# A change to a kernel

A Trainium2 kernel in raw Bass. Each change is traced through the code before it is run; then its result is given, and at the end why.

## The inputs

From the reference program:

~~~python
D_MODEL = 1024
BATCH = 1
SEQ = 512
DEPTH = 2
GRID_W = 64
CTX_LEN = 256
N_MIXERS = 2
GLA_HEADS = 4
GLA_DK = D_MODEL // 2
GLA_DV = D_MODEL
GLA_HEAD_K = GLA_DK // GLA_HEADS
GLA_HEAD_V = GLA_DV // GLA_HEADS
GLA_GATE_RANK = 16
GLA_TAU = 16.0
GLA_CHUNK = 64
LRU_WIDTH = D_MODEL
LRU_BLOCKS = 4
LRU_BLOCK = LRU_WIDTH // LRU_BLOCKS
LRU_C = 8.0
CONV_W = 4
CONV_LEFT = 2
FFN_HIDDEN = -(-8 * D_MODEL // (3 * 256)) * 256
EPS = 1e-6
kernel_name = "hybrid_gla_rglru_prefix_dit"
_drawn_inputs = setup_inputs
def setup_inputs(seed: int = 0) -> dict:
    key = jax.random.key(seed)
    ks = list(jax.random.split(key, 32))
    n_gla = (DEPTH + 1) // 2
    n_lru = DEPTH // 2
    D = D_MODEL
    nrm = lambda k, shape, s: jax.random.normal(k, shape, jnp.float32) * s
    u_a = jax.random.uniform(ks[21], (n_lru, 2, LRU_WIDTH), jnp.float32, 0.9, 0.999)
    s_root = u_a ** (1.0 / LRU_C)
    return {
        'x': nrm(ks[0], (BATCH, SEQ, D), 1.0),
        'c': nrm(ks[1], (BATCH, D), 1.0),
        'ctx': nrm(ks[2], (BATCH, CTX_LEN, D), 1.0),
        'c_ctx': nrm(ks[3], (D,), 1.0),
        'norm_mix_g': 1.0 + nrm(ks[4], (DEPTH, D), 0.1),
        'norm_ffn_g': 1.0 + nrm(ks[5], (DEPTH, D), 0.1),
        'w_mod': nrm(ks[6], (DEPTH, D, 6 * D), D ** -0.5),
        'b_mod': nrm(ks[7], (DEPTH, 6 * D), 0.02),
        'gla_w_in': nrm(ks[8], (n_gla, D, 2 * GLA_DK + 2 * GLA_DV), D ** -0.5),
        'gla_gate_w1': nrm(ks[9], (n_gla, 2, D, GLA_GATE_RANK), D ** -0.5),
        'gla_gate_w2': nrm(ks[10], (n_gla, 2, GLA_GATE_RANK, GLA_DK), GLA_GATE_RANK ** -0.5),
        'gla_gate_b': nrm(ks[11], (n_gla, 2, GLA_DK), 0.5),
        'gla_head_norm_g': 1.0 + nrm(ks[12], (n_gla, GLA_HEAD_V), 0.1),
        'gla_w_out': nrm(ks[13], (n_gla, GLA_DV, D), GLA_DV ** -0.5),
        'lru_w_in': nrm(ks[14], (n_lru, D, 2 * LRU_WIDTH), D ** -0.5),
        'lru_conv_w': nrm(ks[15], (n_lru, CONV_W, LRU_WIDTH), CONV_W ** -0.5),
        'lru_conv_b': nrm(ks[16], (n_lru, LRU_WIDTH), 0.02),
        'lru_gate_a_w': nrm(ks[17], (n_lru, 2, LRU_BLOCKS, LRU_BLOCK, LRU_BLOCK), LRU_BLOCK ** -0.5),
        'lru_gate_a_b': nrm(ks[18], (n_lru, 2, LRU_WIDTH), 0.1),
        'lru_gate_x_w': nrm(ks[19], (n_lru, 2, LRU_BLOCKS, LRU_BLOCK, LRU_BLOCK), LRU_BLOCK ** -0.5),
        'lru_gate_x_b': nrm(ks[20], (n_lru, 2, LRU_WIDTH), 0.1),
        'lru_lambda': jnp.log(s_root) - jnp.log1p(-s_root),
        'lru_w_out': nrm(ks[22], (n_lru, LRU_WIDTH, D), LRU_WIDTH ** -0.5),
        'ffn_w1': nrm(ks[23], (DEPTH, D, FFN_HIDDEN), D ** -0.5),
        'ffn_w3': nrm(ks[24], (DEPTH, D, FFN_HIDDEN), D ** -0.5),
        'ffn_w2': nrm(ks[25], (DEPTH, FFN_HIDDEN, D), FFN_HIDDEN ** -0.5),
        'final_norm_g': 1.0 + nrm(ks[26], (D,), 0.1),
    }
def setup_inputs(seed=0):
    import zlib
    import numpy as np
    out = dict(_drawn_inputs(seed))
    spreads = {}
    factors = {'lru_gate_a_b': 4.921}
    for name, (base, spread) in spreads.items():
        noise = np.random.default_rng([zlib.crc32(name.encode()), seed]).standard_normal(out[name].shape)
        drawn = base * np.exp(spread * noise) if base else spread * noise
        out[name] = __import__('jax').numpy.asarray(drawn.astype(out[name].dtype))
    for name, factor in factors.items():
        out[name] = (out[name] * factor).astype(out[name].dtype)
    return out
~~~

## The kernel

This version passes the check below. Parts that the changes do not touch are left out, as marked.

~~~python
# ... lines 1 to 3 stand in the diff
P = 128
F32 = mybir.dt.float32
F32R = mybir.dt.float32r
BF16 = mybir.dt.bfloat16
I32 = mybir.dt.int32
ALU = mybir.AluOpType
ACT = mybir.ActivationFunctionType
LAT, CTX = 512, 256
TOK = LAT + CTX
D = 1024
KT = D // P
HEADS = 4
# ... lines 16 to 22 left out
ROWS = LAT // GRID_W
# ... lines 24 to 31 left out
BLOCKS = 4
def duo_table():
    begun = [("turn", i) for i in range(4)] + [("stat", 0), "tlow"]
    ended = list(begun)
# ... lines 36 to 38 left out
    for h in range(HEADS):
# ... lines 40 to 42 left out
        add(("qk", h), ("v", h), ("kt", h))
# ... lines 44 to 48 left out
    add(("o", HEADS - 1))
    begun += [("out", 0, 0), ("ot", HEADS - 1)]
    ended += [("ot", HEADS - 1), ("out", 0, 0)]
    add(*[("out", 0, n) for n in range(1, 4)])
    def ffn(layer):
        for part, (first, n) in enumerate(FFN_PARTS):
            for i in range(first // 2, (first + n) // 2):
                add(("w1", layer, i), ("w3", layer, i))
            add(*[("w2", layer, part, i) for i in range(4)])
    add(("stat", 1))
    ffn(0)
    add(("stat", 2), ("lu", 0), ("lu", 1))
    for n in range(BLOCKS):
        add(*[("lg", n, g) for g in range(4)])
        if n < BLOCKS - 2:
            add(("lu", n + 2))
        elif n == BLOCKS - 2:
            add(("ly", BLOCKS - 1))
# ... lines 67 to 69 left out
    slots, used, table = {}, [0, 0], {}
# ... lines 71 to 73 left out
    for name in begun:
        table[name] = (slots[name], used[slots[name]], ended.index(name))
        used[slots[name]] += 1
    assert len(begun) == len(ended) == len(table)
    return table
def chunk_table():
    names = ["gate1"]
    for h in range(HEADS):
        names += [("qk", h), ("v", h), ("g", h)]
    names += [("out", 0, n) for n in range(4)]
    def ffn(layer):
        out = []
        for part, (first, n) in enumerate(FFN_PARTS):
            for i in range(first // 2, (first + n) // 2):
                out += [("w1", layer, i), ("w3", layer, i)]
            out += [("w2", layer, part, i) for i in range(4)]
        return out
    names += ffn(0) + [("lu", 0), ("lu", 1)]
    for n in range(BLOCKS - 1):
        names += [("lg", n), ("ly", n), ("lu", n + 2) if n < BLOCKS - 2 else ("ly", BLOCKS - 1)]
    names.append(("lg", BLOCKS - 1))
    names += [("out", 1, n) for n in range(4)] + ffn(1)
    return {name: i for i, name in enumerate(names)}
# ... lines 97 to 103 stand in the diff
V_BMOD, V_NMIX, V_NFFN = 0, 96, 112
V_C, V_GB, V_HN, V_CW, V_CB, V_BA, V_BX, V_LAM, V_END = 0, 16, 24, 26, 58, 66, 82, 98, 114
class Steps:
    def __init__(self, eng, sem):
        self.eng, self.sem, self.k = eng, sem, 0
    def mark(self, ins):
        ins.then_inc(self.sem, 1)
        self.k += 1
    def wait(self):
        self.eng.wait_ge(self.sem, self.k)
# ... lines 114 to 116 left out
def build(nc, x, c, ctx_in, c_ctx, norm_mix_g, norm_ffn_g, w_mod, b_mod, gla_w_in, gla_gate_w1, gla_gate_w2,
# ... lines 118 to 120 left out
    with es:
# ... lines 122 to 127 left out
        def place(name, shape, dt, offset):
            return nc.alloc_sbuf_tensor_at(name, shape, dt, offset=offset)
        KB = 1024
        X_AT, A_AT, H_AT = region(24 * KB), region(48 * KB), region(48 * KB)
        W_AT, M_AT, T_AT = region(48 * KB), region(8 * KB), region(24 * KB)
# ... lines 133 to 136 left out
            return place(name, shape, dt, region(n))
        xres = place("xres", [P, KT, TOK], F32, X_AT)
        a_hi = place("a_hi", [P, KT, TOK], F32R, A_AT)
# ... lines 140 to 148 stand in the diff
        mod_first = [place("mod_first0", [P, 8, D], F32, H_AT), place("mod_first1", [P, 8, D], F32, A_AT)]
        vec_rows = place("vec_rows", [P, 2, P], F32, A_AT + 32 * KB)
        x_rows = place("x_rows", [P, TT, D], F32, T_AT)
        sq = [place(f"sq{b}", [P, 2, TOK], F32, T_AT + 6 * KB * b) for b in range(2)]
        sqsum = place("sqsum", [P, TOK], F32, T_AT + 12 * KB)
        rdiag = place("rdiag", [P, TT, P], F32, T_AT + 15 * KB)
        normed = [place(f"normed{b}", [P, TOK], F32, T_AT + 18 * KB + 3 * KB * b) for b in range(2)]
        o_all = place("o_all", [P, 8, TOK], F32, H_AT)
        t_low = place("t_low", [64, TOK], F32, H_AT + 18 * KB)
        gate2 = place("gate2", [64, 2, P], F32, H_AT + 22 * KB)
        states = place("states", [P, 22, 256], F32, H_AT + 24 * KB)
        k_end = place("k_end", [P, 2, TOK], F32, H_AT + (24 + 16) * KB)
        q_dec = place("q_dec", [P, 2, TOK], F32, T_AT)
        k_inv = place("k_inv", [P, 2, TOK], F32, T_AT + 6 * KB)
        att = place("att", [P, 12, P], F32, T_AT + 6 * KB)
        zg = place("zg", [P, 2, TOK], F32, T_AT + 12 * KB)
        k_tok = place("k_tok", [P, 12, P], F32, T_AT + 12 * KB)
        bcum = place("bcum", [P, 2, TOK], F32, T_AT + 18 * KB)
        v_tok = place("v_tok", [P, TT, 256], F32, T_AT + 18 * KB)
        o_tok = place("o_tok", [P, TT, 256], F32, H_AT + 24 * KB)
        gate = place("gate", [P, 2, TOK], F32, T_AT)
        hid = place("hid", [P, 2, TOK], F32, T_AT + 6 * KB)
# ... lines 171 to 173 left out
        lru_y = place("lru_y", [P, 2, LAT], F32, H_AT + 16 * KB)
        gates_r = place("gates_r", [P, 4, 2, TOK], F32, H_AT + 20 * KB)
        u_hi = place("u_hi", [P, 2, TOK], F32R, M_AT)
        u_lo0 = place("u_lo0", [P, TOK], F32R, H_AT + 44 * KB)
        u_lo1 = [place("u_lo1_lat", [P, LAT], F32R, M_AT + 6 * KB),
                 place("u_lo1_ctx", [P, CTX], F32R, H_AT + 47 * KB)]
        scan_h = [place(f"scan_h{b}", [P, 2, TOK], F32, T_AT + 6 * KB * b) for b in range(2)]
        u_pad = place("u_pad", [P, 2, UW + 4], F32, T_AT + 12 * KB)
        last_y = place("last_y", [P, 2, LAT], F32, T_AT + 12 * KB)
        UP_END = T_AT + 12 * KB + 2 * 4 * (UW + 4)
        u_conv = place("u_conv", [P, 2, UW], F32, -(-UP_END // 32) * 32)
        assert UP_END + 32 + 8 * UW <= T_AT + 24 * KB + 1024
        a_squares = [xres[:, 3 * t:3 * t + 3, LAT:TOK] for t in range(2)]
        final_g = place("final_g", [P, D], F32, M_AT)
        y_rows = [place(f"y_rows{b}", [P, D], F32, T_AT + 4 * KB * b) for b in range(4)]
        y_junk = place("y_junk", [P, D], F32, T_AT + 16 * KB)
# ... lines 190 to 207 left out
        duo_psum = [es.enter_context(nc.psum_tensor(f"duo{b}", [P, 3, 512], F32)) for b in range(2)]
        vec_psum = es.enter_context(nc.psum_tensor("vec_psum", [P, 512], F32))
        mod_psum = es.enter_context(nc.psum_tensor("mod_psum", [P, 512], F32))
        def sem(name):
            return es.enter_context(nc.semaphore(name))
        consts_made, pads_made, pick_made = sem("consts_made"), sem("pads_made"), sem("pick_made")
# ... lines 214 to 220 stand in the diff
                                                      sem("mod_ready"))
        gate2_zeroed, gate2_loaded = sem("gate2_zeroed"), sem("gate2_loaded")
        duo_done = sem("duo_done")
        duo_moved = [sem(f"duo_moved{b}") for b in range(2)]
        act_step, dve_step = sem("act_step"), sem("dve_step")
        token_summed, rooted, diag_ready = sem("token_summed"), sem("rooted"), sem("diag_ready")
        squared, summed, scaled, hi_split, a_ready = (sem("squared"), sem("summed"), sem("scaled"),
                                                      sem("hi_split"), sem("a_ready"))
        z_logged, cum_ready, exps_ready = sem("z_logged"), sem("cum_ready"), sem("exps_ready")
        o_scale_ready, gated = sem("o_scale_ready"), sem("gated")
        hid_ready, att_ready = sem("hid_ready"), sem("att_ready")
        scans_added, fifth_state = sem("scans_added"), sem("fifth_state")
        early_hi, early_split = sem("early_hi"), sem("early_split")
        conv_done, u_ready, a_sq, factor, root, scanned, lruc_ready = (
            sem("conv_done"), sem("u_ready"), sem("a_sq"), sem("factor"), sem("root"), sem("scanned"),
            sem("lruc_ready"))
        u_rounded, swept = sem("u_rounded"), sem("swept")
        y_done, y_moved = sem("y_done"), sem("y_moved")
        y_rooted, final_g_loaded, stored = sem("y_rooted"), sem("final_g_loaded"), sem("stored")
# ... lines 240 to 245 stand in the diff
            return duo(name)[:].rearrange("p b n -> p (b n)")
        def state_psum(name, s):
            bank, half = (2, s - 4) if s > 3 else (s % 2, s // 2)
            return duo(name)[:, bank, half * 256:half * 256 + 256]
        def wait_done(eng, name):
            eng.wait_ge(duo_done, DUO[name][2] + 1)
# ... lines 252 to 257 left out
        TURNED = slice(256, 272)
        A_READY = {key: KT * n - (6 if n > 4 else 0) for key, n in A_ORDER.items()}
        block = es.enter_context(nc.Block())
        @block.sync
# ... lines 262 to 273 stand in the diff
            def mod_pieces(s, *pieces):
                v = w_mod[s // 6].rearrange("(k p) n -> p k n", p=P)
                for p in pieces:
                    sp.wait_ge(mod_used, 8 * (s - SEC_HEAD) + p + 1)
                    sp.dma_start(mod_ring[p % 2][:], v[:, :, bass.ds((s % 6) * D + p * P, P)]).then_inc(
                        mod_loaded[p % 2], 16)
            def rows(dst, src):
                sp.dma_start(dst, src).then_inc(vec_loaded, 16)
            r0, r1 = vec_rows[:, 0], vec_rows[:, 1]
            rows(r0[V_BMOD:V_BMOD + 96], b_mod.rearrange("l (m p) -> (l m) p", p=P))
            rows(r0[V_NMIX:V_NMIX + 16], norm_mix_g.rearrange("l (m p) -> (l m) p", p=P))
            rows(r0[V_NFFN:V_NFFN + 16], norm_ffn_g.rearrange("l (m p) -> (l m) p", p=P))
            rows(r1[V_C:V_C + 8], c.rearrange("b (m p) -> (b m) p", p=P))
            rows(r1[V_C + 8:V_C + 16], c_ctx.rearrange("(m p) -> m p", p=P))
            rows(r1[V_GB:V_GB + 8], gla_gate_b.rearrange("j d (m p) -> (j d m) p", p=P))
            rows(r1[V_HN:V_HN + 2], gla_head_norm_g.rearrange("j (m p) -> (j m) p", p=P))
            rows(r1[V_CW:V_CW + 32], lru_conv_w.rearrange("j w (m p) -> (j w m) p", p=P))
            rows(r1[V_CB:V_CB + 8], lru_conv_b.rearrange("j (m p) -> (j m) p", p=P))
            rows(r1[V_BA:V_BA + 16], lru_gate_a_b.rearrange("j d (m p) -> (j d m) p", p=P))
            rows(r1[V_BX:V_BX + 16], lru_gate_x_b.rearrange("j d (m p) -> (j d m) p", p=P))
            rows(r1[V_LAM:V_LAM + 16], lru_lambda.rearrange("j d (m p) -> (j d m) p", p=P))
            def first_section(b):
                sec = SEC_FIRST[b]
                for k in range(0, KT, 2):
                    sp.dma_start(mod_first[b][:, k:k + 2], w_mod[0].rearrange("(k p) n -> p k n", p=P)[
                        :, k:k + 2, sec * D:(sec + 1) * D]).then_inc(first_loaded[b][k // 2], 16)
            first_section(0)
            sp.dma_start(x_rows[:, 0:4], x[0].rearrange("(t p) n -> p t n", p=P)).then_inc(x_loaded, 16)
            sp.dma_start(x_rows[:, 4:6], ctx_in[0].rearrange("(t p) n -> p t n", p=P)).then_inc(x_loaded, 16)
            first_section(1)
            sp.wait_ge(pads_made, 1)
            g1 = gla_gate_w1[0].rearrange("d (k p) r -> d p k r", p=P)
# ... lines 306 to 312 stand in the diff
                columns(("v", h), gla_w_in[0], 2 * LAT + 256 * h)
            def g_load(h):
                columns(("g", h), gla_w_in[0], 2 * LAT + D + 256 * h)
            def gate2_load(h):
                for d in range(2):
                    sp.dma_start(gate2[32 * d:32 * d + RANK, d], gla_gate_w2[0, d, :, bass.ds(h * P, P)]
# ... lines 319 to 321 left out
            sp.wait_ge(gate2_zeroed, 1)
            gate2_load(0)
            g_load(0)
            for h in range(HEADS):
                s = SEC_HEAD + h
                if h < HEADS - 1:
                    wait_done(sp, ("gate", h))
# ... lines 329 to 333 left out
                if h < HEADS - 1:
# ... lines 335 to 338 left out
                if h < HEADS - 1:
# ... lines 340 to 345 left out
            def ffn_loads(layer):
                for part, (first, n) in enumerate(FFN_PARTS):
# ... lines 348 to 351 left out
                    w2 = ffn_w2[layer, first * P:(first + n) * P]
                    for i in range(4):
                        columns(("w2", layer, part, i), w2, 256 * i, rows=n)
                        if layer == 0 and i == 0:
                            j = 2 * (first + n) + 2
# ... lines 357 to 363 stand in the diff
            columns(("lu", 1), lru_w_in[0], D + 256)
            for n in range(BLOCKS - 1):
                gate_columns(n)
                columns(("ly", n), lru_w_in[0], 256 * n)
                if n < BLOCKS - 2:
                    columns(("lu", n + 2), lru_w_in[0], D + 256 * (n + 2))
            columns(("ly", BLOCKS - 1), lru_w_in[0], 256 * (BLOCKS - 1))
            gate_columns(BLOCKS - 1)
# ... lines 372 to 374 left out
            wait_done(sp, ("lg", BLOCKS - 1, 3))
            sp.dma_start(final_g[:], final_norm_g.partition_broadcast(P)).then_inc(final_g_loaded, 16)
            y_dram = out[0].rearrange("(t p) n -> t p n", p=P)
            for t in range(4):
                wait_moved(sp, ("fin", t))
                sp.dma_start(y_dram[t], y_rows[t][:]).then_inc(stored, 16)
            sp.wait_ge(stored, 64)
        @block.gpsimd
        def _(pool):
            pool.memset(raw[0][:, :, 0:P], 0.0).then_inc(pads_made, 1)
# ... lines 385 to 397 left out
            pool.affine_select(out=mask[:, 1], in_=mask[:, 1], compare_op=ALU.is_ge, fill=0.0, base=0,
                               pattern=[[-1, P]], channel_multiplier=1).then_inc(pads_made, 1)
            pool.wait_ge(pads_made, 3)
# ... lines 401 to 409 stand in the diff
            for ch in range(1, CH[("out", 1, 1)]):
                low(ch)
            wait_done(pool, ("ly", BLOCKS - 1))
# ... lines 413 to 419 left out
            for ch in range(CH[("out", 1, 1)], len(CH)):
                low(ch)
        @block.tensor
        def _(pe):
            def duo_wait(name):
                slot, use, _ = DUO[name]
                if use:
                    pe.wait_ge(duo_moved[slot], use)
            def done(ins):
# ... lines 429 to 439 stand in the diff
                    opens = k == 0 and (begin is None or begin or part == 0)
                    pe.matmul(tile_out(ps, t, part, n), wh, act_hi[:, k, s:s + n], start=opens, stop=False,
                              skip_group_check=True)
                for part, s, n in parts:
                    pe.matmul(tile_out(ps, t, part, n), wh, act_lo[:, k, s:s + n], start=False, stop=False,
                              skip_group_check=True)
                for part, s, n in parts:
                    mm = pe.matmul(tile_out(ps, t, part, n), wl, act_hi[:, k, s:s + n], start=False, stop=last,
                                   skip_group_check=True)
                return mm
            def tile_rows(chunk, name, parts, act_hi, act_lo, ks, rows=8, ready=None):
                for k in ks:
                    if ready is not None:
                        ready(k)
                    for t in range(2):
                        mm = tile_row(chunk, name, parts, act_hi, act_lo, rows, k, t, begin=t == 0)
                return mm
            def tile_pair(chunk, name, parts, act_hi, act_lo, rows=8, ready=None, cols=(0, 1), k0=0):
                chunk_wait(chunk)
                duo_wait(name)
                if ready is not None and len(cols) == 2:
                    done(tile_rows(chunk, name, parts, act_hi, act_lo, range(rows), rows, ready))
                    return
                for t in cols:
                    for k in range(rows):
                        if ready is not None:
                            ready(k)
                        mm = tile_row(chunk, name, parts, act_hi, act_lo, rows, k, t, k0)
# ... lines 468 to 501 left out
            def token_sums(n, parts):
# ... lines 503 to 505 left out
                for t in range((parts[-1][1] + parts[-1][2]) // P):
                    mm = pe.matmul(duo(q)[:, 1, 2 * t:2 * t + 2], sqsum[:, t * P:(t + 1) * P], ones[:, 0:2], start=True,
                                   stop=True, skip_group_check=True)
                mm.then_inc(token_summed, 1)
            def spread(n, parts):
                q = ("stat", n)
                pe.wait_ge(diag_ready, n + 1)
                for part, s, w in parts:
                    mm = pe.matmul(tile_out(duo(q), 0, part, w), ones[:],
# ... lines 515 to 520 left out
            def first_section(b, between=None):
                if b:
                    pe.wait_ge(mod_ready, b)
                for k in range(KT):
                    if between is not None and k == KT - 2:
# ... lines 526 to 529 left out
                    for n, ps in enumerate((mod_psum, vec_psum)):
                        mm = pe.matmul(ps[g:g + 32, :], cs[:, k], mod_first[b][:, k, n * 512:(n + 1) * 512], start=k < 4,
# ... lines 532 to 545 left out
            for i in range(4):
                q = ("turn", i)
                duo_wait(q)
                for t in range(2):
                    f = 2 * i + t
                    for tau in range(TT):
                        dst = (duo(q)[:, t, tau * P:(tau + 1) * P] if tau < 4
                               else duo(q)[:, 2, t * CTX + (tau - 4) * P:t * CTX + (tau - 3) * P])
                        mm = pe.transpose(dst, x_rows[:, tau, f * P:(f + 1) * P], ident[:])
                mm.then_inc(duo_done, 1)
            first_section(1, lambda: token_sums(0, BOTH))
            tile_pair("gate1", "tlow", BOTH, a_hi, a_lo, ready=a_wait(("prep", 0, 0)), cols=(0,))
            wait_moved(pe, "tlow")
            def gate_matmuls(h):
# ... lines 560 to 562 left out
                for d in range(2):
                    for part, s, n in BOTH:
                        mm = pe.matmul(tile_out(duo(q), d, part, n), gate2[:, d], t_low[:, s:s + n], start=True,
                                       stop=True, skip_group_check=True)
                done(mm)
            def v_matmuls(h):
# ... lines 569 to 575 stand in the diff
                        ah, al = a_hi[:, k, tau * P:(tau + 1) * P], a_lo[:, k, tau * P:(tau + 1) * P]
                        pe.matmul(dst, ah, hi[:, k], start=k == 0, stop=False, skip_group_check=True)
                        pe.matmul(dst, ah, lo[:, k], start=False, stop=False, skip_group_check=True)
                        mm = pe.matmul(dst, al, hi[:, k], start=False, stop=k == KT - 1, skip_group_check=True)
                done(mm)
            def k_turns(h):
                q = ("kt", h)
                wait_moved(pe, ("qk", h))
# ... lines 584 to 610 left out
            def o_matmuls(h):
# ... lines 612 to 618 left out
                for tau in range(TT):
                    for d in range(2):
                        for c in range(2):
                            n = 2 * tau + c
                            s = STATE_BEFORE[d][n]
                            if s is not None:
# ... lines 625 to 637 left out
            for h in range(HEADS):
# ... lines 639 to 643 left out
                tile_pair(("qk", h), ("qk", h), BOTH, a_hi, a_lo)
# ... lines 645 to 665 left out
            o_matmuls(HEADS - 1)
            mod_slot((5, 6), (5, 7))
            def project_out(layer, parts):
                for n in range(4):
                    name = ("out", layer, n)
                    if layer == 0 and n == 0:
# ... lines 672 to 675 left out
                        o_turns(HEADS - 1)
# ... lines 677 to 690 left out
            def ffn(layer, parts):
                norm_sums(2 * layer + 1, parts)
                for part, (first, n) in enumerate(FFN_PARTS):
# ... lines 694 to 701 left out
                    for i in range(4):
                        name = ("w2", layer, part, i)
                        hb = HID[layer][part]
                        rd = (lambda k: pe.wait_ge(hid_ready, hb + k // 2 + 1) if k % 2 == 0 else None)
                        tile_pair(name, name, parts, h_hi, h_lo, rows=n, ready=rd if i == 0 else None)
# ... lines 707 to 713 left out
            norm_sums(2, BOTH)
            tile_pair(("lu", 0), ("lu", 0), BOTH, a_hi, a_lo, ready=a_wait(("prep", 1, 0)))
            tile_pair(("lu", 1), ("lu", 1), BOTH, a_hi, a_lo)
# ... lines 717 to 723 stand in the diff
                    row = 4 * (gi % 2) + 2 * (gi // 2)
                    for t in range(2):
                        for k in range(2):
                            wh, wl = hi[:, row + k, t * P:(t + 1) * P], lo[:, row + k, t * P:(t + 1) * P]
                            for part, s, w in BOTH:
                                pe.matmul(tile_out(duo(q), t, part, w), wh, u_hi[:, k, s:s + w], start=k == 0,
                                          stop=False, skip_group_check=True)
                            for part, s, w in BOTH:
                                pe.matmul(tile_out(duo(q), t, part, w), wh,
                                          u_lo1[part][:] if k else u_lo0[:, s:s + w], start=False, stop=False,
                                          skip_group_check=True)
                            for part, s, w in BOTH:
                                mm = pe.matmul(tile_out(duo(q), t, part, w), wl, u_hi[:, k, s:s + w], start=False,
                                               stop=k == 1, skip_group_check=True)
                    done(mm)
            def y_tiles(n):
                chunk_wait(("ly", n))
                if n:
# ... lines 742 to 748 stand in the diff
                        pe.matmul(ps[:], wh, a_hi[:, k, 0:LAT], start=k == 0, stop=False, skip_group_check=True)
                        pe.matmul(ps[:], wh, a_lo[:, k, 0:LAT], start=False, stop=False, skip_group_check=True)
                        mm = pe.matmul(ps[:], wl, a_hi[:, k, 0:LAT], start=False, stop=k == KT - 1,
                                       skip_group_check=True)
                mm.then_inc(y_done, 1)
            for n in range(BLOCKS):
                gate_tiles(n)
                if n < BLOCKS - 1:
                    y_tiles(n)
                if n < BLOCKS - 2:
                    tile_pair(("lu", n + 2), ("lu", n + 2), BOTH, a_hi, a_lo)
                elif n == BLOCKS - 2:
                    tile_pair(("ly", BLOCKS - 1), ("ly", BLOCKS - 1), ONLY_LAT, a_hi, a_lo)
            project_out(1, ONLY_LAT)
            ffn(1, ONLY_LAT)
            wait_moved(pe, ("w2", 1, 2, 2))
            wait_moved(pe, ("w2", 1, 2, 3))
            for t in range(4):
                q = ("fin", t)
                duo_wait(q)
                for f in range(KT):
                    mm = pe.transpose(duo(q)[:, f // 4, (f % 4) * P:(f % 4 + 1) * P], xres[:, f, t * P:(t + 1) * P],
                                      ident[:])
                done(mm)
# ... lines 773 to 785 stand in the diff
            def tile_psum(q, t, part):
                ps = duo(q)
                return ps[:, t, :] if part == 0 else ps[:, 2, t * CTX:(t + 1) * CTX]
# ... lines 789 to 793 left out
            def prep(layer, which, parts):
# ... lines 795 to 798 left out
                act.activation(rms[:, 0, 0:tiles], duo(q)[:, 1, 0:2 * tiles:2],
# ... lines 800 to 804 left out
                for m in range(KT):
                    act.wait_ge(scaled, 8 * n + m + 1)
                    for part, s, w in parts:
                        dst, src = a_hi[:, m, s:s + w], normed[m % 2][:, s:s + w]
                        if part == 0 and (layer, which) == (1, 0):
                            dst = dst.rearrange("p (c r) -> p r c", r=ROWS)
                            src = src.rearrange("p (r c) -> p r c", r=ROWS)
                        ins = act.activation(dst, src, ACT.Identity, bias=mod[:, sec, m, part:part + 1])
                    ins.then_inc(hi_split, 1)
            def row_copy(s, h):
                act.wait_ge(mod_used, 8 * s + 4 * h - 10)
                act.wait_ge(mod_turned, 2 * s + h)
                act.activation(sec_buffer(s, h)[:], mod_psum[:], ACT.Copy).then_inc(mod_rowed, 1)
# ... lines 818 to 821 left out
            def first_copy(b):
# ... lines 823 to 825 left out
                for n, ps in enumerate((mod_psum, vec_psum)):
                    act.activation(first_rows[:, n * 512:(n + 1) * 512], ps[:], ACT.Copy).then_inc(mod_rowed, 1)
            first_copy(0)
            for i in (1, 3):
                q = ("turn", i)
                wait_done(act, q)
                steps.mark(act.activation(xres[:, 2 * i:2 * i + 2, 0:LAT], part_psum(q, 0), ACT.Copy))
                moved(act.activation(xres[:, 2 * i:2 * i + 2, LAT:TOK], part_psum(q, 1), ACT.Copy), q)
            for i in range(4):
# ... lines 835 to 841 stand in the diff
            act.wait_ge(l_w, 1)
            act.activation(lw[:, 0], lw[:, 3], ACT.Exp, scale=-1.0).then_inc(l_exp, 1)
# ... lines 844 to 850 stand in the diff
                    steps.mark(act.activation(o_tok[:, tau], flat(("o", h))[:, tau * 256:(tau + 1) * 256], ACT.Square,
                                              accum_out=o_rms[:, 0, tau:tau + 1]))
                steps.wait()
# ... lines 854 to 861 left out
            for h in range(HEADS):
# ... lines 863 to 884 left out
                steps.mark(act.activation(k_inv[:], bcum[:], ACT.Exp, scale=-1.0 / TAU))
                steps.mark(act.activation(k_end[:], zg[:], ACT.Exp, scale=1.0 / TAU))
                steps.mark(act.activation(decay[:, 0], bcum[:, 0, CHUNK - 1::CHUNK], ACT.Exp, scale=1.0 / TAU))
# ... lines 888 to 905 stand in the diff
                if layer == 1:
                    wait_done(act, ("lg", BLOCKS - 1, 3))
                for m in range(0 if layer == 0 else 6, KT):
                    if layer == 0 and m == 4:
                        o_scales(HEADS - 1)
                    if m % 2 == 0:
                        act.wait_ge(gated if layer == 0 else scanned, m // 2 + 1 + layer)
                    act.activation(a_hi[:, m, 0:width], src[:, m, 0:width], ACT.Copy).then_inc(hi_split, 1)
                if layer == 0:
                    row_copy(5, 1)
                residual_loop(("out", layer), PAIRS[2 * layer + 1], width)
            def residual_loop(of, pair, width):
                names = [of + (n,) for n in range(4)]
# ... lines 919 to 925 stand in the diff
                    if pair is not None:
                        square(pair + n, n, width)
            def ffn(layer, parts):
                for part, (first, n) in enumerate(FFN_PARTS):
                    for i in range(first // 2, (first + n) // 2):
# ... lines 931 to 933 left out
                            wait_moved(act, ("w3", layer, i - 1))
                        for k, s, w in parts:
                            ins = act.activation(gate[:, :, s:s + w], part_psum(w1, k), ACT.Silu)
# ... lines 937 to 949 stand in the diff
            act.preload_act_table_set("sqrt_and_others")
            prep(0, 1, BOTH)
# ... lines 952 to 954 left out
            def block_input(q):
                wait_done(act, q)
                steps.mark(act.activation(u_pad[:, :, 2:2 + LAT], part_psum(q, 0), ACT.Copy))
                moved(act.activation(u_pad[:, :, 2 + LAT + GAP:2 + UW], part_psum(q, 1), ACT.Copy), q)
            def round_u(n):
                act.wait_ge(conv_done, n + 1)
                steps.mark(act.activation(u_hi[:, :, 0:LAT], u_conv[:, :, 0:LAT], ACT.Copy))
                act.activation(u_hi[:, :, LAT:TOK], u_conv[:, :, LAT + GAP:UW], ACT.Copy).then_inc(u_rounded, 1)
            def sigmoids(n, d):
                if n:
                    act.wait_ge(swept, 2 * (n - 1) + d + 1)
                for g in range(2):
                    qd = ("lg", n, 2 * d + g)
# ... lines 968 to 982 left out
                wait_moved(act, ("lg", n, 2 * d))
                wait_moved(act, ("lg", n, 2 * d + 1))
# ... lines 985 to 991 left out
            def lru_block(n):
                last = n == BLOCKS - 1
# ... lines 994 to 1000 stand in the diff
                        steps.mark(act.activation(gates_r[:, 2 * d, t], gates_r[:, 2 * d, t], ACT.Exp,
                                                  scale=lru_c[:, 1, bass.ds(8 * d + 2 * n + t, 1)]))
                act.preload_act_table_set("sqrt_and_others")
                steps.wait()
# ... lines 1005 to 1011 stand in the diff
                square_a(n, 3)
                for d in range(2):
                    act.wait_ge(factor, 5 * n + 3 + 2 * d)
                    act.activation(scan_h[d][:], scan_h[d][:], ACT.Sqrt).then_inc(root, 1)
                if last:
                    return
                act.wait_ge(scanned, n + 1)
                for t, ps in enumerate((mod_psum, vec_psum)):
                    ins = act.activation(lru_y[:, t], ps[:], ACT.Gelu_apprx_tanh)
                    if t == 0:
                        steps.mark(ins)
# ... lines 1023 to 1040 stand in the diff
            act.preload_act_table_set("sqrt_and_others")
            prep(1, 1, ONLY_LAT)
            ffn(1, ONLY_LAT)
            for t in range(4):
                q = ("fin", t)
                wait_done(act, q)
                steps.link(act.activation(y_junk[:], duo(q)[:, 0:2, :].rearrange("p b n -> p (b n)"), ACT.Square,
# ... lines 1048 to 1051 left out
        def _(dve):
            steps = Steps(dve, dve_step)
            def part_psum(q, part):
                ps = duo(q)
                return ps[:, 0:2, :] if part == 0 else ps[:, 2, :].rearrange("p (t n) -> p t n", t=2)
            def tile_psum(q, t, part):
                ps = duo(q)
                return ps[:, t, :] if part == 0 else ps[:, 2, t * CTX:(t + 1) * CTX]
            def section(s, row):
                dve.wait_ge(mod_turned, 2 * s + 2)
                ps, c0 = (mod_psum, 0) if s in (0, 1) else (vec_psum, TURNED.start)
                dve.tensor_tensor(mod[:, row], ps[:, c0:c0 + 16].rearrange("p (m v) -> p m v", v=2),
# ... lines 1064 to 1075 left out
            def prep(layer, which, parts):
# ... lines 1077 to 1106 left out
                for m in range(KT):
# ... lines 1108 to 1115 left out
                    for part, s, w in parts:
                        dst, hi, src = a_lo[:, m, s:s + w], a_hi[:, m, s:s + w], normed[m % 2][:, s:s + w]
                        if part == 0 and (layer, which) == (1, 0):
                            dst = dst.rearrange("p (c r) -> p r c", r=ROWS)
                            hi = hi.rearrange("p (c r) -> p r c", r=ROWS)
                            src = src.rearrange("p (r c) -> p r c", r=ROWS)
                        ins = dve.scalar_tensor_tensor(out=dst, in0=src, scalar=mod[:, sec, m, part:part + 1],
                                                       in1=hi.bitcast(F32), op0=ALU.add, op1=ALU.subtract)
# ... lines 1124 to 1182 left out
            for h in range(HEADS):
# ... lines 1184 to 1199 left out
                q = ("qk", h)
# ... lines 1201 to 1228 left out
                for g, (d, chunks) in enumerate(STATE_GROUPS):
                    qu = ("u", h, g)
                    wait_done(dve, qu)
                    for i, n in enumerate(chunks):
                        u = state_psum(qu, i)
                        new = STATE_AFTER[d][n]
                        if STATE_BEFORE[d][n] is None:
# ... lines 1236 to 1245 left out
            def split_low(layer, m, width):
                src = o_all if layer == 0 else lru_o
                dve.wait_ge(hi_split, m + 9 if layer == 0 else m + 27)
                dve.tensor_tensor(a_lo[:, m, 0:width], src[:, m, 0:width], a_hi[:, m, 0:width].bitcast(F32),
                                  ALU.subtract).then_inc(a_ready, 1)
            def project_out(layer, parts):
                for m in range(0 if layer == 0 else 6, KT):
                    if layer == 0 and m == 4:
                        o_rows(HEADS - 1)
                    if layer == 0 and m == 6:
                        o_columns(HEADS - 1)
# ... lines 1257 to 1260 left out
            def residual_loop(of, layer, place_, parts, pair=None, permuted=False):
                if pair is not None:
                    clear_sum()
                dve.wait_ge(mod_ready, 6 * layer + place_ + 1)
                for n in range(4):
                    q = of + (n,)
                    wait_done(dve, q)
                    for t in range(2):
                        for part, s, w in parts:
                            tile = 2 * n + t
                            xt = xres[:, tile, s:s + w]
                            src = tile_psum(q, t, part)
                            if permuted:
                                xt = xt.rearrange("p (r c) -> p r c", r=ROWS)
                                src = src.rearrange("p (c r) -> p r c", r=ROWS)
                            ins = dve.scalar_tensor_tensor(out=xt, in0=src,
# ... lines 1277 to 1283 left out
                    if of == ("w2", 0, 2) and n == 1:
                        section(11, 11)
                    if pair is not None:
                        add_squares(pair + n, parts[-1][1] + parts[-1][2])
            def ffn(layer, parts):
                width = parts[-1][1] + parts[-1][2]
                for part, (first, n) in enumerate(FFN_PARTS):
# ... lines 1291 to 1308 left out
                    residual_loop(("w2", layer, part), layer, 5, parts,
# ... lines 1310 to 1346 left out
            def lru_block(n):
                last = n == BLOCKS - 1
                for d in range(2):
                    wait_moved(dve, ("lg", n, 1 + 2 * d))
# ... lines 1351 to 1356 left out
                if not last:
                    dve.wait_ge(factor, 5 * n + 1)
                    dve.wait_ge(u_ready, n + 1)
                    conv(n + 1, ("lu", n + 1))
# ... lines 1361 to 1391 left out
                if last:
                    wait_moved(dve, ("ly", n))
# ... lines 1394 to 1397 left out
            conv(0, ("lu", 0))
            split_u(0)
            for n in range(BLOCKS):
# ... lines 1401 to 1405 left out
            for t in range(4):
# ... lines 1407 to 1409 left out
                moved(dve.scalar_tensor_tensor(out=y_rows[t][:], in0=duo(q)[:, 0:2, :].rearrange("p b n -> p (b n)"),
# ... lines 1411 to 1426 left out
def kernel(**inputs):
    import numpy as _np
    import concourse.bacc as _bacc
    from concourse import mybir as _mybir
    from concourse.bass_utils import run_bass_kernel_spmd as _run
    nc = _bacc.Bacc("TRN2", target_bir_lowering=False, num_devices=1)
    arrays, args = {}, []
    for name in _INS:
        a = _np.ascontiguousarray(inputs[name])
        arrays[f"in_{name}_dram"] = a
        args.append(nc.dram_tensor(f"in_{name}_dram", a.shape, _mybir.dt.from_np(a.dtype), kind="ExternalInput").ap())
    args.append(nc.dram_tensor("out_dram", (1, LAT, D), _mybir.dt.float32, kind="ExternalOutput").ap())
# ... lines 1439 to 1441 left out
~~~

## The check

Each version is built for the chip and then run in the instruction-level simulator with its race detector on. The run must end, and the outputs must be finite and agree with the reference within bounds. A version can fail by a data race, a semaphore race, a deadlock, NaN or inf, wrong values, a read of memory that it has not written, or a refusal by the build. The simulator fills memory that was never written with NaN and refuses most reads of bytes that still belong to an earlier tile.

## Change 1, to the kernel above

~~~diff
--- before.py
+++ after.py
@@ -1,3 +1,4 @@
+import itertools
 from contextlib import ExitStack
 import concourse.bass as bass
 from concourse import mybir
@@ -97,7 +98,7 @@
 def raw_counts(chunks):
     counts = []
     for name, ch in chunks.items():
-        counts.append((counts[ch - 2] if ch >= 2 else 0) + (64 if name[0] == "lg" else 32))
+        counts.append((counts[ch - 3] if ch >= 3 else 0) + (64 if name[0] == "lg" else 32))
     return counts
 SEC_FIRST = [1, 0]
 SEC_HEAD = 2
@@ -140,9 +141,9 @@
         a_lo = place("a_lo", [P, KT, TOK], F32R, A_AT + 24 * KB)
         h_hi = place("h_hi", [P, 8, TOK], F32R, H_AT)
         h_lo = place("h_lo", [P, 8, TOK], F32R, H_AT + 24 * KB)
-        raw = [place(f"raw{b}", [P, 8, 256], F32, W_AT + 8 * KB * b) for b in range(2)]
-        w_hi = [place(f"w_hi{b}", [P, 8, 256], F32R, W_AT + 8 * KB * (2 + b)) for b in range(2)]
-        w_lo = [place(f"w_lo{b}", [P, 8, 256], F32R, W_AT + 8 * KB * (4 + b)) for b in range(2)]
+        raw = [place(f"raw{b}", [P, 8, 256], F32, W_AT + 8 * KB * b) for b in range(3)]
+        w_hi = [place(f"w_hi{b}", [P, 8, 256], F32R, W_AT + 8 * KB * (3 + b)) for b in range(3)]
+        w_lo = [place(f"w_lo{b}", [P, 8, 256], F32R, W_AT + 8 * KB * b) for b in range(3)]
         mod_ring = [place(f"mod_ring{b}", [P, 8, P], F32, M_AT + 4 * KB * b) for b in range(2)]
         sec_rows = [place("sec_rows0", [P, 512], F32, H_AT + 46 * KB), place("sec_rows1", [P, 512], F32, T_AT + 22 * KB)]
         first_rows = place("first_rows", [P, D], F32, W_AT + 40 * KB)
@@ -214,7 +215,7 @@
         vec_loaded, x_loaded = sem("vec_loaded"), sem("x_loaded")
         first_loaded = [[sem(f"first_loaded{b}_{k}") for k in range(4)] for b in range(2)]
         vec_turned, vec_ready, cs_ready = sem("vec_turned"), sem("vec_ready"), sem("cs_ready")
-        raw_loaded = [sem(f"raw_loaded{b}") for b in range(2)]
+        raw_loaded = [sem(f"raw_loaded{b}") for b in range(3)]
         hi_ready, lo_ready = sem("hi_ready"), sem("lo_ready")
         mod_loaded = [sem(f"mod_loaded{b}") for b in range(2)]
         mod_used, mod_rowed, mod_turned, mod_ready = (sem("mod_used"), sem("mod_rowed"), sem("mod_turned"),
@@ -240,6 +241,9 @@
         l_exp, l_w = sem("l_exp"), sem("l_w")
         DUO, CH = duo_table(), chunk_table()
         LOADED = raw_counts(CH)
+        HEIGHT = [6 if name[0] == "w2" and name[2] == 2 else 8 for name in CH]
+        LOWS = list(itertools.accumulate([0] + [h // 2 for h in HEIGHT]))
+        USERS = [("tlow" if name == "gate1" else name + (3,) if name[0] == "lg" else name) for name in CH]
         def duo(name):
             return duo_psum[DUO[name][0]]
         def flat(name):
@@ -262,12 +266,16 @@
         def _(sp):
             def load(name, *pieces):
                 ch = CH[name]
-                if ch >= 2:
-                    sp.wait_ge(lo_ready, 4 * (ch - 1))
+                if ch >= 3:
+                    used = USERS[ch - 3]
+                    if used[0] == "ly" and used[1] < BLOCKS - 1:
+                        sp.wait_ge(y_done, used[1] + 1)
+                    else:
+                        wait_done(sp, used)
                 for dst, src in pieces:
-                    sp.dma_start(dst, src).then_inc(raw_loaded[ch % 2], 16)
+                    sp.dma_start(dst, src).then_inc(raw_loaded[ch % 3], 16)
             def columns(name, w, col, rows=8):
-                r = raw[CH[name] % 2]
+                r = raw[CH[name] % 3]
                 v = w.rearrange("(k p) n -> p k n", p=P)
                 m = rows // 2
                 load(name, (r[:, 0:m], v[:, 0:m, bass.ds(col, 256)]), (r[:, m:rows], v[:, m:rows, bass.ds(col, 256)]))
@@ -306,7 +314,7 @@
             load("gate1", (raw[0][:, :, 0:RANK], g1[0]), (raw[0][:, :, 32:32 + RANK], g1[1]))
             qk = gla_w_in[0, :, 0:2 * LAT].rearrange("(k p) (s n) -> p k s n", p=P, s=2)
             def qk_load(h):
-                r = raw[CH[("qk", h)] % 2]
+                r = raw[CH[("qk", h)] % 3]
                 load(("qk", h), (r[:, :, 0:P], qk[:, :, 0, bass.ds(h * P, P)]),
                      (r[:, :, P:2 * P], qk[:, :, 1, bass.ds(h * P, P)]))
             def v_load(h):
@@ -357,7 +365,7 @@
                             mod_pieces(6 + j // 8, j % 8, j % 8 + 1)
             ffn_loads(0)
             def gate_columns(n):
-                r = raw[CH[("lg", n)] % 2]
+                r = raw[CH[("lg", n)] % 3]
                 load(("lg", n), *[(r[:, 4 * g + 2 * d:4 * g + 2 * d + 2], w[0, d, n].rearrange("(k p) j -> p k j", p=P))
                                   for g, w in enumerate((lru_gate_a_w, lru_gate_x_w)) for d in range(2)])
             columns(("lu", 0), lru_w_in[0], D)
@@ -401,9 +409,9 @@
             pool.memset(mask[0:CHUNK, 0, CHUNK:P], 0.0)
             pool.memset(mask[CHUNK:P, 1, 0:CHUNK], 0.0).then_inc(consts_made, 1)
             def low(ch, cols=256):
-                b = ch % 2
+                b = ch % 3
                 pool.wait_ge(hi_ready, ch + 1)
-                for k in range(0, 8, 2):
+                for k in range(0, HEIGHT[ch], 2):
                     pool.tensor_tensor(w_lo[b][:, k:k + 2, 0:cols], raw[b][:, k:k + 2, 0:cols],
                                        w_hi[b][:, k:k + 2, 0:cols].bitcast(F32), ALU.subtract).then_inc(lo_ready, 1)
             low(0, P)
@@ -429,11 +437,11 @@
                 ins.then_inc(duo_done, 1)
             def chunk_wait(name):
                 pe.wait_ge(hi_ready, CH[name] + 1)
-                pe.wait_ge(lo_ready, 4 * (CH[name] + 1))
+                pe.wait_ge(lo_ready, LOWS[CH[name] + 1])
             def tile_out(ps, t, part, n):
                 return ps[:, t, 0:n] if part == 0 else ps[:, 2, t * CTX:t * CTX + n]
             def tile_row(chunk, name, parts, act_hi, act_lo, rows, k, t, k0=0, begin=None):
-                ps, hi, lo = duo(name), w_hi[CH[chunk] % 2], w_lo[CH[chunk] % 2]
+                ps, hi, lo = duo(name), w_hi[CH[chunk] % 3], w_lo[CH[chunk] % 3]
                 last = k == rows - 1
                 wh, wl = hi[:, k0 + k, t * P:(t + 1) * P], lo[:, k0 + k, t * P:(t + 1) * P]
                 for part, s, n in parts:
@@ -569,7 +577,7 @@
                 chunk_wait(("v", h))
                 q = ("v", h)
                 duo_wait(q)
-                hi, lo = w_hi[CH[q] % 2], w_lo[CH[q] % 2]
+                hi, lo = w_hi[CH[q] % 3], w_lo[CH[q] % 3]
                 for tau in range(TT):
                     dst = duo(q)[:, tau // 2, (tau % 2) * 256:(tau % 2) * 256 + 256]
                     for k in range(KT):
@@ -717,7 +725,7 @@
             def gate_tiles(n):
                 pe.wait_ge(u_ready, n + 1)
                 chunk_wait(("lg", n))
-                hi, lo = w_hi[CH[("lg", n)] % 2], w_lo[CH[("lg", n)] % 2]
+                hi, lo = w_hi[CH[("lg", n)] % 3], w_lo[CH[("lg", n)] % 3]
                 for gi in range(4):
                     q = ("lg", n, gi)
                     duo_wait(q)
@@ -742,7 +750,7 @@
                     pe.wait_ge(y_moved, n)
                 else:
                     pe.wait_ge(mod_ready, 12)
-                hi, lo = w_hi[CH[("ly", n)] % 2], w_lo[CH[("ly", n)] % 2]
+                hi, lo = w_hi[CH[("ly", n)] % 3], w_lo[CH[("ly", n)] % 3]
                 for t, ps in enumerate((mod_psum, vec_psum)):
                     for k in range(KT):
                         wh, wl = hi[:, k, t * P:(t + 1) * P], lo[:, k, t * P:(t + 1) * P]
@@ -773,13 +781,11 @@
         @block.scalar
         def _(act):
             steps = Steps(act, act_step)
-            def high(name, q_before=None, cols=256, rows=8):
+            def high(name, cols=256):
                 ch = CH[name]
-                b = ch % 2
+                b = ch % 3
                 act.wait_ge(raw_loaded[b], LOADED[ch])
-                if q_before is not None:
-                    wait_done(act, q_before)
-                act.activation(w_hi[b][:, 0:rows, 0:cols], raw[b][:, 0:rows, 0:cols], ACT.Copy).then_inc(hi_ready, 1)
+                act.activation(w_hi[b][:, 0:HEIGHT[ch], 0:cols], raw[b][:, 0:HEIGHT[ch], 0:cols], ACT.Copy).then_inc(hi_ready, 1)
             def part_psum(q, part):
                 ps = duo(q)
                 return ps[:, 0:2, :] if part == 0 else ps[:, 2, :].rearrange("p (t n) -> p t n", t=2)
@@ -835,7 +841,7 @@
                 wait_moved(act, ("turn", i))
             for n in range(4):
                 square(n, n, TOK)
-            high("gate1", None, P)
+            high("gate1", P)
             prep(0, 0, BOTH)
             high(("qk", 0))
             act.preload_act_table_set("natural_log_exp_and_others")
@@ -844,7 +850,7 @@
             wait_done(act, "tlow")
             steps.mark(act.activation(t_low[:, 0:LAT], duo("tlow")[0:64, 0, :], ACT.Copy))
             moved(act.activation(t_low[:, LAT:TOK], duo("tlow")[0:64, 2, 0:CTX], ACT.Copy), "tlow")
-            high(("v", 0), "tlow")
+            high(("v", 0))
             def o_scales(h):
                 wait_done(act, ("o", h))
                 for tau in range(TT):
@@ -888,18 +894,18 @@
                 act.activation(decay[:, 1], bcum[:, 1, 0::CHUNK], ACT.Exp, scale=1.0 / TAU).then_inc(exps_ready, 1)
                 if h:
                     row_copy(s - 1, 1)
-                high(("g", h), ("qk", h))
+                high(("g", h))
                 act.preload_act_table_set("silu_and_others")
                 act.wait_ge(exps_ready, h + 1)
                 wait_done(act, ("v", h))
                 moved(act.activation(v_tok[:].rearrange("p t n -> p (t n)"), flat(("v", h)), ACT.Copy), ("v", h))
-                high(("qk", h + 1) if h < HEADS - 1 else ("out", 0, 0), ("v", h))
+                high(("qk", h + 1) if h < HEADS - 1 else ("out", 0, 0))
                 wait_done(act, ("kt", h))
                 moved(act.activation(k_tok[:].rearrange("p t n -> p (t n)"), flat(("kt", h)), ACT.Copy), ("kt", h))
                 row_copy(s, 0)
                 silu_gate(h)
                 act.preload_act_table_set("natural_log_exp_and_others")
-                high(("v", h + 1) if h < HEADS - 1 else ("out", 0, 1), ("g", h))
+                high(("v", h + 1) if h < HEADS - 1 else ("out", 0, 1))
             def split_out(layer, parts):
                 src = o_all if layer == 0 else lru_o
                 width = parts[-1][1] + parts[-1][2]
@@ -919,7 +925,7 @@
                 for n, name in enumerate(names):
                     ahead = {v: k for k, v in CH.items()}.get(CH[name] + 2)
                     if ahead is not None:
-                        high(ahead, name)
+                        high(ahead)
                     if of == ("out", 0) and n == 3:
                         row_copy(6, 0)
                     wait_moved(act, name)
@@ -937,13 +943,13 @@
                             if k == parts[-1][0]:
                                 moved(ins, w1)
                         for name in (w1, w3):
-                            high({v: k for k, v in CH.items()}[CH[name] + 2], name)
+                            high({v: k for k, v in CH.items()}[CH[name] + 2])
                         if layer == 0:
                             row_copy(6 + (i + 1) // 2, (i + 1) % 2)
                     last = layer == 1 and part == len(FFN_PARTS) - 1
                     if last:
                         for b in range(2):
-                            high(("w2", 1, part, 2 + b), ("w2", 1, part, b))
+                            high(("w2", 1, part, 2 + b))
                     else:
                         residual_loop(("w2", layer, part), PAIRS[2] if part == len(FFN_PARTS) - 1 else None, TOK)
             split_out(0, BOTH)
@@ -994,7 +1000,7 @@
                 act.preload_act_table_set("sigmoid_and_others")
                 sigmoids(n, 0)
                 sigmoids(n, 1)
-                high([("lu", 2), ("lu", 3), ("ly", 3), ("out", 1, 1)][n], ("lg", n, 3))
+                high([("lu", 2), ("lu", 3), ("ly", 3), ("out", 1, 1)][n])
                 steps.wait()
                 for d in range(2):
                     for t in range(2):
@@ -1005,7 +1011,6 @@
                 square_a(n, 0)
                 square_a(n, 1)
                 if not last:
-                    act.wait_ge(y_done, n + 1)
                     high(("lg", n + 1))
                     round_u(n + 1)
                 square_a(n, 2)
@@ -1023,18 +1028,18 @@
                 ins.then_inc(y_moved, 1)
                 if n < BLOCKS - 2:
                     block_input(("lu", n + 2))
-                    high(("ly", n + 1), ("lu", n + 2))
+                    high(("ly", n + 1))
                 else:
                     y = ("ly", BLOCKS - 1)
                     wait_done(act, y)
                     moved(act.activation(last_y[:], part_psum(y, 0), ACT.Gelu_apprx_tanh), y)
-                    high(("out", 1, 0), y)
+                    high(("out", 1, 0))
             act.wait_ge(lruc_ready, 1)
             block_input(("lu", 0))
-            high(("lg", 0), ("lu", 0))
+            high(("lg", 0))
             round_u(0)
             block_input(("lu", 1))
-            high(("ly", 0), ("lu", 1))
+            high(("ly", 0))
             for n in range(BLOCKS):
                 lru_block(n)
             split_out(1, ONLY_LAT)
~~~

### Trace

1. Hunks in order.
 - `itertools` import; `raw_counts` steps back 3.
 - `raw`, `w_hi` and `w_lo` become three slots each; `w_lo[b]` sits at `W_AT + 8 * KB * b`, the bytes of `raw[b]`.
 - `raw_loaded` becomes three semaphores.
 - New tables `HEIGHT`, `LOWS` and `USERS`.
 - SP `load` waits for the PE user of chunk ch-3 instead of `lo_ready`.
 - `columns`, `qk_load`, `gate_columns`: slot index mod 3.
 - Pool `low`: mod 3, rows up to `HEIGHT[ch]`.
 - PE `chunk_wait` uses `LOWS`; slot indices in `tile_row`, `v_matmuls`, `gate_tiles`, `y_tiles` are mod 3.
 - ACT `high` loses `q_before` and `rows`; every call loses its second argument.
 - `act.wait_ge(y_done, n + 1)` is removed from `lru_block`.

2. Space. raw 0 to 24 KB, w_hi 24 to 48 KB, w_lo 0 to 24 KB, inside the 48 KB of `W_AT`. `first_rows` at 40 KB covers 40 to 44 KB, which is now `w_hi[2]`. Its first writer there is `high(("v", 0))`, chunk 2. Could it overwrite rows that PE still turns? ACT issues it after `wait_done(act, "tlow")`, and PE issues `first_section(1, ...)` before the tlow tiles. MATMULs complete in program order, so PE reads of `first_rows` issued inside the section are over. The body of that section is partly left out.

3. In-place low part. Pool writes `w_lo[b]` over `raw[b]`, element for element with equal shape and 4-byte dtype. ACT reads raw in `high`, and Pool waits `hi_ready >= ch + 1`, so ACT has finished. All operands are in SBUF, legal for GpSimd. Pool reads and writes rows k:k+2 in the same instruction at the same positions, and each core keeps to its own partitions.

4. Reload. Chunk 3, ("g",0), goes into raw[0] after `USERS[0]` = "tlow" is done. That PE work waited for hi 1 and `LOWS[1]` = 4, so the DMA is behind Pool's write and PE's reads of w_lo[0] and w_hi[0]. `high(("g", 0))` waits `raw_loaded[0]` at 32 + 32 = 64, hence also follows the last reader of w_hi[0]. Chunk 4 waits for ("qk",0), chunk 5 for ("v",0). A slot's loads are never in flight together, so each semaphore count is unambiguous.

5. Middle and late chunks. FFN_HIDDEN is 2816, 22 tiles, consistent with parts of 8, 8 and 6. `name[2] == 2` marks the part of 6 rows, giving three `low` instructions, and `LOWS` adds 3. `high` copies 6 rows, and PE uses `rows=n`. No unwritten row is read. An "lg" chunk has four DMAs, 64 in the count; its user is ("lg",n,3), the fourth gate tile. ("ly",n) for n < 3 uses `y_done`, n + 1. ("ly",3) is a duo name.

6. Do the longer SP waits block? Load ch now needs PE through ch-3. `high` of ch formerly had to follow PE of ch-2, so ACT's old order was at least as strict. SP itself may stop earlier, before `mod_pieces` that PE's `mod_slot` needs. Most of the interleaving (lines 329 to 345, 348 to 351) is left out, so a cycle can be neither shown nor excluded.

7. Waits dropped from `high`. ("g",h) dropped qk done; `wait_done(act, ("v", h))` follows shortly, and PE order covers qk. ("qk",h+1) dropped v, already awaited two lines above. In `residual_loop`, `wait_moved(act, name)` follows. In `ffn`, w3 loses its wait, but ACT's next gate write is kept behind `wait_moved(act, ("w3", layer, i - 1))`. In `lru_block`, `sigmoids` already waits for the gate tiles. For the last w2 columns, the next ACT work waits for ("fin",t).

8. The remaining removal is `act.wait_ge(y_done, n + 1)`. It guarded the old reuse of ("ly",n)'s w_hi slot by ("lg",n+1). Did it guard anything else? Later in the same function ACT runs:
 `act.wait_ge(scanned, n + 1)`
 `for t, ps in enumerate((mod_psum, vec_psum)):`
 `ins = act.activation(lru_y[:, t], ps[:], ACT.Gelu_apprx_tanh)`.
 Those two banks are written by PE in `y_tiles(n)`, whose only completion mark is `mm.then_inc(y_done, 1)` after both halves. These reads used the removed wait and have no `y_done` wait of their own.

9. Does another chain give PE's y completion to ACT? Relative chunk order: lu0, lu1, lg0, ly0, lu2, lg1, ly1, lu3, lg2, ly2, ly3, lg3, out10.
 - Block 0: `high(("lu", 2))` has a load behind lu1; `high(("lg", 1))` has a load behind ("lg",0,3). PE issues `gate_tiles(0)` and then `y_tiles(0)`, so both waits are met before y_tiles(0). ACT needs y_done = 1. The SP wait for y_done 1 is on the load of ly1, and ACT consumes ly1 only in `high(("ly", n + 1))`, after the Gelu.
 - Block 1: lu3 is behind lu2; lg2 is behind ("lg",1,3). SP's y_done 1 lies before them, but the needed value is 2.
 - Block 2: ly3 is behind lu3; lg3 is behind ("lg",2,3). The load behind y_done 3 is out10, again used after the Gelu.

10. Other ACT waits there: `round_u(n + 1)` waits `conv_done`, fed by lu(n+1), which PE issues before y_tiles(n) in every block. `factor`, `swept` and `scanned` come from DVE or the scan work on gates and u. In blocks 0 to 2 DVE's printed waits are for ("lg",n,...) moved, `factor` and `u_ready`, none later on PE than the gates. Lines 1361 to 1391 and 1394 to 1397 are left out, the latter probably where `scanned` is raised; nothing printed there names `y_done`. A product needing lru_y could not precede the Gelu that makes it, so `scanned` n + 1 has no visible reason to carry y completion.

11. The reverse direction holds: PE waits `y_moved` n before rewriting the banks. Only write-then-read is open. The Trainium skill's page "PSUM — Partial Sum Buffer" says that a TensorE write and a ScalarE read of one bank and quadrant are not arbitrated and must be guarded by semaphore. Here PE write and ACT read share mod_psum and vec_psum, first in block 0. Even if the scans usually last longer than 48 matmuls, no increment orders the pair, which is what a race detector reports.

12. Forecast. The rotation, counts, row heights and in-place low part hold. Possible: an SP cycle in unseen loads. Stronger: the Gelu read of mod_psum and vec_psum in `lru_block(0)` has lost its sole visible order against `y_tiles(0)`. It is open on every schedule unless a hidden DVE line waits for y_done. A data race is expected.

Verdict before the run: it fails with a data race (chance of passing: 13 in 100).

### Result

The version failed with a data race.

~~~text
PsumBankConflict: PSUM bank conflict (core 0): Activation READ(mod_psum) and the earlier PE WRITE(mod_psum) both use PSUM bank 7, partitions 0-31, and nothing orders them: the earlier instruction is PE instruction #6458 and engine Activation is only synchronized with PE instructions through #6434.
Prior Instruction I-8110 :  PE Matmult out=[dt.float32@mod_psum_set:[[512, 128], [1, 512]]] in=[dt.float32r@a_hi_50_set+5376:[[6144, 128], [1, 512]], dt.float32r@w_lo0_60_set+1792:[[2048, 128], [1, 128]]] start_tensor_calc=False stop_tensor_calc=True tile_size=(128, 128) tile_position=(0, 0) 
Current Instruction I-11391 : ACT Activation wait:S[scanned]>=1 out=[dt.float32@lru_y_94_set:[[1024, 128], [1, 512]]] in=[dt.float32@mod_psum_set:[[512, 128], [1, 512]], 0, 1, 0] func=ActivationFunctionType.Gelu_apprx_tanh  update:S[act_step]++1
~~~

## Trying a fix

Steps 8 to 11 found this fault. ACT's `mod_psum` read waits only `S[scanned]>=1`; its PE knowledge ends at #6434. The 24 matmuls of the first half of `y_tiles(0)` run through #6458, whose `w_lo0` offset 1792 is `k` 7. The read needs its own `y_done` wait.

~~~diff
--- before.py
+++ after.py
@@ -1022,4 +1022,5 @@
                     return
                 act.wait_ge(scanned, n + 1)
+                act.wait_ge(y_done, n + 1)
                 for t, ps in enumerate((mod_psum, vec_psum)):
                     ins = act.activation(lru_y[:, t], ps[:], ACT.Gelu_apprx_tanh)
~~~

`y_done` reaches `n + 1` only after both halves of `y_tiles(n)`, so one wait covers both Gelu reads in blocks 0 to 2; block 3 returns earlier. PE's inputs for these tiles come from `high(("ly", n))`, issued before `lru_block(n)`, so no cycle is visible. The weight slots keep their three-way rotation. The remaining risk is a second race or a blocked load in the later chunks, which the failing run had not reached. Chance of passing: 88 in 100.

The patched version passed the check.

The message and the run confirm that the Gelu read of `mod_psum` needed an order behind `y_tiles(n)`, which the `y_done` wait gives; the code shows the same need for `vec_psum`, which the message does not name. The run also shows that the later chunks end without a race or a blocked load in the simulator; the patched version was not run on a chip. The patch cures the fault. It gives up no part of the three-slot rotation. Because `y_done` is raised only after both halves, the Gelu read of `mod_psum` also waits for the matmuls into `vec_psum`, which it does not need; the wait before the change did the same. Another place to mend shows in the diff: the wait's old one, ahead of `high(("lg", n + 1))`.

## Why change 1 failed

The deciding rule is in the message and in the Trainium skill's "PSUM — Partial Sum Buffer": a TensorE write and a ScalarE read of one bank and quadrant need a semaphore. Before the change, the `y_done` wait ahead of `high(("lg", n + 1))` also protected the Gelu reads. A chip is exposed too, if the two overlap (not run): error 1004 or wrong data, or an unfinished sum if the Gelu comes early.

The trace in hindsight. Step 8 decided it, by asking what else the removed `y_done` wait guarded; steps 9 and 10 followed the other chains, and they hold. Recounted: `CH` gives ("ly", 0) index 54, slot 0; ("lu", 2) is 55 with its load behind ("lu", 1), 52; ("lg", 1) is 56 behind ("lg", 0), 53. Step 10 rested partly on left-out DVE lines; the message settles that `scanned` carried no `y_done` order to that read. Step 6 left open a possible SP cycle in left-out loads; the patched version keeps those loads and ran to its end, so it does not have that deadlock. Step 2's left-out section body raised no report there either.

To carry over. When a buffer rotation makes a semaphore wait look needless, list every later access that the wait also ordered, PSUM reads included, and find for each another order behind the accesses it must follow.
